# A change to a kernel

A Trainium2 kernel in raw Bass. Each change is traced through the code before it is run; then its result is given, and at the end why.

## The inputs

From the reference program:

~~~python
D_MODEL = 1024
BATCH = 1
SEQ = 256
DEPTH = 2
HEAD_DIM = 64
NSA_HEADS = 8
NSA_GROUPS = 2
CMP_BLOCK = 32
CMP_STRIDE = 16
CMP_HIDDEN = 256
SEL_BLOCK = 64
SEL_TOPK = 8
NSA_WINDOW = 512
SWA_HEADS = 8
SWA_GROUPS = 2
SWA_WINDOW = 128
FOX_HEADS = 8
FOX_GATE_BIAS = 3.0
Q_BLOCK = 128
REL_BUCKETS = 32
REL_MAX_DIST = 128
D_FF = 2816
N_BRANCH = 3
LN_EPS = 1e-5
DN_ALPHA = (2 * DEPTH) ** 0.25
DN_BETA = (8 * DEPTH) ** -0.25
W_A = NSA_HEADS * HEAD_DIM
KV_A = NSA_GROUPS * HEAD_DIM
W_B = SWA_HEADS * HEAD_DIM
KV_B = SWA_GROUPS * HEAD_DIM
W_C = FOX_HEADS * HEAD_DIM
D_IN = W_A + 6 * KV_A + 3 * NSA_HEADS + W_B + 2 * KV_B + 3 * W_C + FOX_HEADS
N_MIXERS = 2
SSD_D_INNER = 2 * D_MODEL
SSD_HEAD_DIM = 64
SSD_N_HEADS = SSD_D_INNER // SSD_HEAD_DIM
SSD_N_GROUPS = 4
SSD_HEADS_PER_GROUP = SSD_N_HEADS // SSD_N_GROUPS
SSD_D_STATE = 128
SSD_D_CONV = 4
SSD_CHUNK = 128
SSD_CONV_DIM = SSD_D_INNER + 2 * SSD_N_GROUPS * SSD_D_STATE
ATT_HEAD_DIM = 64
ROPE_THETA = 500000.0
def setup_inputs(seed=0):
    out = dict(first_inputs(seed))
    for name, value in second_inputs(seed + 1).items():
        if name != "x":
            out[name + "_2"] = value
    return out
def setup_inputs(seed=0):
    import zlib
    import numpy as np
    out = dict(_drawn_inputs(seed))
    spreads = {}
    factors = {'cmp_pe_k': 28.302,
     'cmp_pe_v': 5.167,
     'swa_sinks': 7.675,
     'fox_b_f': 39.64,
     'b_gate': 51.826,
     'ssd_conv_b_2': 3.151,
     'ssd_d_2': 30.103,
     'ssd_norm_w_2': 5.033,
     'moe_b_router_group_2': 18.366,
     'moe_b_router_expert_2': 6.492}
    for name, (base, spread) in spreads.items():
        noise = np.random.default_rng([zlib.crc32(name.encode()), seed]).standard_normal(out[name].shape)
        drawn = base * np.exp(spread * noise) if base else spread * noise
        out[name] = jnp.asarray(drawn.astype(out[name].dtype))
    for name, factor in factors.items():
        out[name] = (out[name] * factor).astype(out[name].dtype)
    return out
~~~

## The kernel

This version passes the check below. Parts that the changes do not touch are left out, as marked.

~~~python
from contextlib import ExitStack, contextmanager
import numpy as np
import concourse.bass as bass
from concourse import mybir
F32 = mybir.dt.float32
F32R = mybir.dt.float32r
I32 = mybir.dt.int32
ALU = mybir.AluOpType
ACT = mybir.ActivationFunctionType
AX = mybir.AxisListType.X
P = 128
D = 1024
S = 256
KT = D // P
TT = S // P
DEPTH = 2
HD = 64
SCALE = HD ** -0.5
NEG = -1e30
D_FF = 2816
CHUNK = 256
# ... lines 22 to 25 left out
NC_CMP = 15
RING = 8
EXTRA = 4
TURN = RING + EXTRA
# ... lines 30 to 32 left out
UNITS = 3
UNIT = SLOT // 2
ARENA = 14192
# ... lines 36 to 41 left out
SLOTS = 64
class Signal:
    def __init__(self, sem, credit=0):
        self.sem = sem
        self.base = credit
        self.issued = credit
    def one(self):
        self.issued += 1
        return 1
    def at(self, n):
        return self.base + n
class Chain:
    def __init__(self, sem):
        self.sem = sem
# ... lines 56 to 60 left out
class WeightStream:
# ... lines 62 to 65 left out
        self.used = used
# ... lines 67 to 69 left out
        self.before = []
        self.key = []
        self.last = [None] * RING
        self.total = [0] * (RING + EXTRA)
        self.release = {}
# ... lines 75 to 77 left out
    def slot(self, pos):
        return self.piece(self.key[pos])
    def enter(self, key, loads):
        pos = len(self.loads)
# ... lines 82 to 89 left out
    def add(self, *loads):
        return self.enter(len(self.loads) % RING, loads)
    def direct(self, *loads):
        pos = self.add(*loads)
# ... lines 94 to 97 left out
        self.release[pos] = (self.used, self.used_total)
# ... lines 99 to 101 left out
    def turns(self, source, n):
# ... lines 103 to 105 left out
        for i in range(n):
            for q in range(TURN):
                pos = self.enter(q, (source(q, 0),) if i == 0 else ())
# ... lines 109 to 111 left out
        for q in range(RING):
            pos = p0 + (n - 1) * TURN + q
# ... lines 114 to 116 left out
    def issue(self, sp, upto):
        for pos in range(self.issued, min(upto, len(self.loads))):
            if self.before[pos] is not None and self.loads[pos]:
                sem, value = self.release[self.before[pos]]
                sp.wait_ge(sem, value)
            for into, src in self.loads[pos]:
                sp.dma_start(into(self.slot(pos)), src).then_inc(self.landed[self.key[pos]], 16)
        self.issued = max(self.issued, upto)
    def ready(self, eng, pos):
        eng.wait_ge(self.landed[self.key[pos]], self.value[pos])
class Units:
# ... lines 128 to 130 left out
        self.split = split
        self.done = done
        self.all = []
        self.parts = None
        self.limit = 0
    def add(self, pos, cut, shape, last=False):
        n = len(self.all)
        self.all.append((pos, cut, shape))
        if last:
            self.stream.release[pos] = (self.split, n + 1)
        return n
# ... lines 142 to 147 left out
    def both(self, n):
        return [self.part(n, which) for which in range(2)]
    def upper(self, act, n):
        if n >= self.limit:
            return
        pos, cut, _ = self.all[n]
        self.stream.ready(act, pos)
        if n >= UNITS:
            act.wait_ge(self.done, n - UNITS + 1)
        act.activation(self.part(n, 0), cut(self.stream.slot(pos)), ACT.Copy).then_inc(self.upper_done, 1)
    def lower(self, dve, n):
        if n >= self.limit:
            return
        pos, cut, _ = self.all[n]
        dve.wait_ge(self.upper_done, n + 1)
        dve.tensor_tensor(self.part(n, 1), cut(self.stream.slot(pos)), self.part(n, 0).bitcast(F32), ALU.subtract).then_inc(self.split, 1)
# ... lines 164 to 167 left out
def rows2(ap):
    return ap.rearrange("p (k n) -> p k n", k=2)
# ... lines 170 to 175 left out
def row_unit(j):
    return (lambda v: rows2(v)[:, j, :]), (D,)
def column_units(c, pos):
# ... lines 179 to 184 stand in the diff
    rows = c.units.all[n][2][1]
    pe.wait_ge(c.units.split, n + 1)
    for k in range(KT):
        if fresh and k % 4 == 0:
            pe.wait_ge(c.x_parts.sem, c.x_parts.at(k // 4 - 1))
        for of_w, of_x in PARTS:
            m = pe.matmul(out[0:rows, :], w[of_w][:, k, :], c.xTp[of_x][:, k, :], start=(k == 0 and (of_w, of_x) == PARTS[0]),
                          stop=(k == KT - 1 and (of_w, of_x) == PARTS[-1]))
    m.then_inc(c.units.done, 1)
def value_products(c, pe, units, bank):
    for j, n in enumerate(units):
        w = c.units.both(n)
        pe.wait_ge(c.units.split, n + 1)
        for t in range(TT):
            for k in range(4):
                for of_w, of_x in PARTS:
                    m = pe.matmul(bank[:, t * S:(t + 1) * S], c.xTp[of_x][:, 4 * j + k, t * P:(t + 1) * P], w[of_w][:, k, :],
# ... lines 202 to 207 stand in the diff
    return rows2, w[r0:r0 + 2 * P, :].rearrange("(k p) n -> p k n", p=P)
class DenseCounts:
# ... lines 210 to 220 left out
        def sem(name):
            return c.counted(f"packed_{name}_{l}").sem
# ... lines 223 to 237 left out
class HeadCounts:
    def __init__(self, c):
        def sem(name):
            return c.counted(f"pairs_{name}")
# ... lines 242 to 252 left out
        self.merged = sem("branch_tiles_merged")
        self.cmp_scores = sem("compressed_scores_in_psum")
        self.cmp_logits = sem("compressed_logits")
        self.cmp_exps = sem("compressed_exponentials")
# ... lines 257 to 262 stand in the diff
        self.split = c.counted("router_parts_ready")
        self.ps = c.counted("router_logits_in_psum")
        self.kept = c.counted("router_logits_kept")
class ProjCounts:
    def __init__(self, c):
        def sem(name):
            return c.counted(f"mix_{name}")
# ... lines 270 to 272 left out
        self.v_ps = sem("value_rows_in_psum")
        self.v_rows = sem("value_rows_kept")
# ... lines 275 to 284 left out
class Core:
    def __init__(self, nc, ctx, a, out):
# ... lines 287 to 291 left out
        def sb(name, shape, dtype=F32):
            return ctx.enter_context(nc.sbuf_tensor(name, shape, dtype))
        self.ring = sb("ring", [P, RING, SLOT])
        self.x = sb("x_rows", [P, TT, D])
        self.xTp = [sb(f"xT_{part}", [P, KT, S], F32R) for part in ("upper", "lower")]
# ... lines 297 to 308 left out
        self.ps = ctx.enter_context(nc.psum_tensor("ps", [P, 8, 512], F32))
        self.scratch = nc.dram_tensor("bias_scratch", [16, 512], F32, kind="Internal").ap()
        self.over = ctx.enter_context(nc.sbuf_tensor("slots_overrun", [1, 1], I32))
        self.lent = 0
# ... lines 313 to 326 left out
        self.acc = self.counted("first_tokens_accumulated")
# ... lines 328 to 339 left out
        self.mix = self.counted("mixer_rows_ready")
# ... lines 341 to 349 left out
        self.proj = ProjCounts(self)
# ... lines 351 to 357 left out
        used = ctx.enter_context(nc.semaphore("weights_used"))
# ... lines 359 to 361 left out
        self.units = Units(self.stream, *unit_sems)
# ... lines 363 to 367 left out
    def open_units(self):
        self.units_scope = ExitStack()
        self.units.parts = self.units_scope.enter_context(self.nc.sbuf_tensor(f"weight_parts_{self.lent}", [P, UNITS, 2, UNIT], F32R))
    def close_units(self):
        self.units_scope.close()
    def open_arena(self, size=ARENA):
        self.arena_scope = ExitStack()
        self.arena = self.arena_scope.enter_context(self.nc.sbuf_tensor(f"arena_{self.lent}", [P, size], F32))
        self.arena_size = size
        self.taken = 0
    def close_arena(self):
        self.arena_scope.close()
        self.lent += 1
# ... lines 381 to 384 left out
    def beside_arena(self, name, words):
        self.close_arena()
        with self.nc.sbuf_tensor(f"{name}_{self.lent}", [P, words], F32R) as rounded:
            self.open_arena(ARENA - words)
# ... lines 389 to 394 stand in the diff
        return s
    def barrier(self):
# ... lines 397 to 415 left out
def setup_stage(c):
    nc, a, ps, block = c.nc, c.a, c.ps, c.block
# ... lines 418 to 446 left out
    def _(act):
        for n in range(UNITS):
            if n == 1:
                for t in range(TT):
                    act.wait_ge(c.setup_pe.sem, t + 1)
                    act.activation(c.xTp[0][:, :, t * P:(t + 1) * P], ps[:, 2 * t:2 * t + 2, :].rearrange("p b (k n) -> p (b k) n", k=4),
                                   ACT.Copy).then_inc(c.xT_hi.sem, c.xT_hi.one())
# ... lines 454 to 492 left out
def flip_bias_stage(c):
# ... lines 494 to 512 left out
    def _(act):
        for h in range(1, N_TILES, 2):
            act.wait_ge(c.aux_pe.sem, c.aux_pe.at(h + 1))
            act.activation(bias_tile(c, h), c.ps[:, h % 8, 0:S], ACT.Copy, scale=1 / SCALE).then_inc(c.aux_act.sem, c.aux_act.one())
    c.next_stage()
class FfnPlan:
    def __init__(self, c, w1, w2):
        s = c.stream
        self.units = []
        for n in range(D_FF // CHUNK):
            gate, up = s.add(col_piece(w1, n * CHUNK)), s.add(col_piece(w1, D_FF + n * CHUNK))
# ... lines 524 to 527 left out
def ffn_stage(c, plan, load_norm, load_first=None):
    ps, s, block = c.ps, c.stream, c.block
# ... lines 530 to 532 left out
    with ExitStack() as scope:
        def sb(name, shape, dtype=F32R):
            return scope.enter_context(c.nc.sbuf_tensor(f"{name}_{c.lent}", shape, dtype))
        h_parts = [sb(f"hidden_{part}", [P, 2, S]) for part in ("upper", "lower")]
# ... lines 537 to 547 left out
        def _(pe):
# ... lines 549 to 554 left out
            def down(n, half, t):
                u = U[6 * n + 4 + half]
                w = c.units.both(u)
                if t == 0:
                    pe.wait_ge(c.units.split, u + 1)
                    pe.wait_ge(c.h_full.sem, c.h_full.at(2 * n + half + 1))
                for cols in range(2):
                    for of_w, of_h in PARTS:
                        mm = pe.matmul(ps[:, 2 * t + cols, :], h_parts[of_h][:, half, t * P:(t + 1) * P], w[of_w][:, cols * 512:(cols + 1) * 512],
# ... lines 564 to 611 left out
    done = [(c.acc.sem, c.acc.issued), (c.units.done, U[-1] + 1)]
    c.next_stage()
    return done, [U[-2] + UNITS, U[-1] + UNITS]
def norm_loader(c, gamma, beta):
    def load(act):
        act.dma_start(c.norm[:, 0, :], gamma.partition_broadcast(P)).then_inc(c.norm_loaded.sem, 16)
        act.dma_start(c.norm[:, 1, :], beta.partition_broadcast(P)).then_inc(c.norm_loaded.sem, 16)
        c.norm_loaded.issued += 32
    return load
def norm_stage(c, weight, done, last=False, lead=(), upto=0):
    nc, ps, block = c.nc, c.ps, c.block
# ... lines 623 to 649 left out
        def variance(t):
            for h in range(2):
                ins = dve.bn_stats(stats[:, t, h, :], c.x[:, t, h * 512:(h + 1) * 512])
            ch.link(dve, ins)
            ch.link(dve, dve.bn_aggr(mv[:, t, :], stats[:, t, :, :].rearrange("p h n -> p (h n)")))
            dve.tensor_scalar(st[:, t, 0:1], mv[:, t, 1:2], LN_EPS / weight ** 2, None, ALU.add).then_inc(c.stat.sem, c.stat.one())
# ... lines 656 to 666 left out
        def lower(n):
            t, h = n % 2, n // 2
            if h == 0:
                dve.wait_ge(c.xT_dve.sem, c.xT_dve.at(t + 1))
            dve.wait_ge(c.xT_hi.sem, c.xT_hi.at(n + 1))
            ins = dve.tensor_tensor(half(c.xTp[1], t, h), half(xT, t, h), half(c.xTp[0], t, h).bitcast(F32), ALU.subtract)
            if t == 1:
                ins.then_inc(c.x_parts.sem, c.x_parts.one())
# ... lines 675 to 700 left out
        def normed(t):
            act.wait_ge(c.stat.sem, c.stat.at(t + 1))
            act.activation(st[:, t, 1:2], st[:, t, 0:1], ACT.Sqrt).then_inc(c.std.sem, c.std.one())
            act.wait_ge(c.rstd.sem, c.rstd.at(t + 1))
            act.activation(c.x[:, t, :], c.x[:, t, :], ACT.Identity, scale=st[:, t, 2:3], bias=st[:, t, 3:4]
                           ).then_inc(c.x_new.sem, c.x_new.one())
# ... lines 707 to 712 left out
        def upper(n):
            t, h = n % 2, n // 2
            sig = (c.xT_dve, c.xT_act)[h]
            act.wait_ge(sig.sem, sig.at(t + 1))
            act.activation(half(c.xTp[0], t, h), half(xT, t, h), ACT.Copy).then_inc(c.xT_hi.sem, c.xT_hi.one())
# ... lines 718 to 771 left out
def attention_stage(c, units, raw, nm, lsum, before=None):
    nc, ps, s = c.nc, c.ps, c.stream
# ... lines 774 to 788 left out
    if True:
        block = c.block
        @block.tensor
        def _(pe):
            keep_clock(c, pe, CLOCK_START)
            for step in range(n + 3):
# ... lines 795 to 817 left out
                if 0 <= u < n:
# ... lines 819 to 823 left out
                    for slot, k0, col in blocks(u):
                        last = seen[slot] + 1 == sum(1 for b in blocks(u) if b[0] == slot)
# ... lines 826 to 878 left out
def transpose_mix(c, rows, outT, n):
# ... lines 880 to 888 left out
    def scalar(act):
        for g in range(n // 2):
            act.wait_ge(c.mixT_ps.sem, c.mixT_ps.at(g + 1))
            act.activation(outT[:, 2 * g:2 * g + 2, :], c.ps[:, 4 + g % 4, :].rearrange("p (f n) -> p f n", f=2),
                           ACT.Copy).then_inc(c.mixT.sem, c.mixT.one())
    return tensor, scalar
class MixPlan:
    def __init__(self, c, l):
# ... lines 897 to 919 left out
        self.gate = [n for i in range(12) for n in column_units(c, s.add(col_piece(a["w_gate"][l], CHUNK * i)))]
        def head_pairs(w, r):
            def part(g):
                return (lambda v: rows2(v)[HD * g:HD * g + HD, :, :]), w[4 * HD * g + P * r:4 * HD * g + P * (r + 1), :].rearrange("(k p) n -> p k n", p=HD)
# ... lines 924 to 930 stand in the diff
    b = {}
    spare = c.E[:, 17 * S:17 * 384]
# ... lines 933 to 970 left out
def mix_projection_stage(c, plan, b, l):
    nc, s, a, ps, block = c.nc, c.stream, c.a, c.ps, c.block
    K = c.proj
# ... lines 974 to 978 left out
    COMPRESS, DECAYS, TURN, CLOSE = 5, 6, 7, 9
    units = [plan.cmp, [plan.gf]] + plan.kv + plan.pairs + plan.kc + plan.vc
    s.release[plan.cw2] = (K.cmp_ps.sem, K.cmp_ps.at(3))
# ... lines 982 to 995 left out
    def _(pe):
        def turned_values(i):
            pe.wait_ge(K.kv_kept.sem, K.kv_kept.at(2 * i + 2))
            if i:
                pe.wait_ge(K.v_rows.sem, K.v_rows.at(i))
            for t in range(TT):
                m = pe.transpose(ps[:, 3, t * P:(t + 1) * P], b["vT"][i][:, t * P:(t + 1) * P], c.ident[:, :])
            m.then_inc(K.v_ps.sem, K.v_ps.one())
        def compress():
            pe.wait_ge(K.blocks.sem, K.blocks.at(1))
            for m in range(16):
                for v in range(2):
                    if m % 8 == 0:
                        s.ready(pe, plan.cw1[m // 8][v])
                    mm = pe.matmul(ps[64 * v:64 * v + 2 * NC_CMP, v, 0:CHUNK], zc[:, v, m, :], cols8(s.slot(plan.cw1[m // 8][v]))[:, m % 8, :],
                                   start=(m == 0), stop=(m == 15))
            mm.then_inc(K.cmp_ps.sem, K.cmp_ps.one())
        def decays():
            pe.wait_ge(K.log_f.sem, K.log_f.at(2))
            for t in range(TT):
                mm = pe.matmul(ps[0:72, 2, 0:S], b["lf"][:, t, :], c.tri[:, t, :], start=(t == 0), stop=(t == 1))
                if t == 0:
                    mm.then_inc(s.used, 4)
            mm.then_inc(K.decay_ps.sem, K.decay_ps.one())
        def turn_compressed():
            pe.wait_ge(K.cmp_hidden.sem, K.cmp_hidden.at(1))
            for v in range(2):
                r = slice(64 * v, 64 * v + 2 * NC_CMP)
                for j in range(2):
                    mm = pe.transpose(ps[:, v, j * 32:j * 32 + 2 * NC_CMP], hrow[r, j * P:(j + 1) * P], c.ident[r, r])
            mm.then_inc(K.cmp_ps.sem, K.cmp_ps.one())
        def close_compressed():
# ... lines 1028 to 1035 left out
            for g in range(2):
                for j in range(2):
                    mm = pe.matmul(ps[:, 2, 64 + g * HD:64 + (g + 1) * HD], b["hidR"][:, j, g, :, :].rearrange("p k n -> p (k n)"),
                                   w2[:, 1, j, :], start=(j == 0), stop=(j == 1))
            mm.then_inc(K.cmp_ps.sem, K.cmp_ps.one())
# ... lines 1041 to 1073 left out
    def _(act):
        ch = c.act_chain
        for g in range(TILES):
# ... lines 1077 to 1085 left out
            elif KV <= g < KV + 3:
                i = g - KV
                act.activation(b["kT"][:, i, :], o[:, 0:S], ACT.Copy).then_inc(K.kv_kept.sem, K.kv_kept.one())
                act.activation(b["vT"][i], o[:, S:2 * S], ACT.Copy).then_inc(K.kv_kept.sem, K.kv_kept.one())
            elif QUERIES <= g < VALUES:
                i = g - QUERIES
                dst = b["qT"][:, 2 * i:2 * i + 2, :] if g < KEYS else b["kT"][:, 3 + 2 * (g - KEYS):5 + 2 * (g - KEYS), :]
                act.activation(dst, o.rearrange("p (j n) -> p j n", j=2), ACT.Copy).then_inc(K.kept_act.sem, K.kept_act.one())
# ... lines 1094 to 1116 left out
    def _(dve):
        ch = c.dve_chain
        for g in range(TILES):
# ... lines 1120 to 1148 left out
            if KV < g <= KV + 3:
                i = g - KV - 1
                dve.wait_ge(K.v_ps.sem, K.v_ps.at(i + 1))
                dve.tensor_copy(b["v"][:, i, :, :], ps[:, 3, 0:S].rearrange("p (t n) -> p t n", t=2)).then_inc(K.v_rows.sem, K.v_rows.one())
# ... lines 1153 to 1168 left out
class Pair:
    def __init__(self, acc, k, values, bias, first=True, last=True, cmp=False, sink=None, fox=None, gate=None):
        self.acc = acc
# ... lines 1172 to 1175 left out
        self.last = last
# ... lines 1177 to 1179 left out
        self.gate = gate
def mix_pairs(b):
# ... lines 1182 to 1184 left out
    for i in range(4):
        pairs.append(Pair(i, b["kT"][:, 0, :], grouped(0), (i, 4 + i), last=False, gate=3 * i + 1))
        pairs.append(Pair(i, b["kT"][:, 1, :], grouped(1), (i, 4 + i), first=False, cmp=True, gate=3 * i + 2))
    for i in range(4):
        pairs.append(Pair(8 + i, b["kT"][:, 3 + i, :], [lambda t, h=h: b["vc"][:, t, h * HD:(h + 1) * HD] for h in (2 * i, 2 * i + 1)],
                          (16, 16), fox=(2 * i, 2 * i + 1)))
# ... lines 1191 to 1197 stand in the diff
    N = len(pairs)
    qT, gates, mT, tmps = b["qT"], b["gates"], b["mT"], b["tmps"]
    BR_BANKS = (7, 6, 4, 5)
    def part(tile, slot):
        at, n = SLOTS_AT[slot]
        return tile[:, at:at + n]
    turns = []
    for p in pairs:
        if p.acc not in turns:
            turns.append(p.acc)
# ... lines 1208 to 1214 stand in the diff
        def _(sp):
            s.issue(sp, plan.end + AHEAD)
        @block.tensor
        def _(pe):
            owed = [0]
# ... lines 1220 to 1282 left out
            def gate_half(i):
                m, half = i // 2, i % 2
                n = plan.gate[m]
                if half == 0:
                    if m >= 2:
                        pe.wait_ge(K.gate_kept.sem, K.gate_kept.at(m - 1))
                    pe.wait_ge(c.units.split, n + 1)
                w = c.units.both(n)
                for k in range(4 * half, 4 * half + 4):
                    for of_w, of_x in PARTS:
                        mm = pe.matmul(ps[:, 7 - m % 2, 0:S], w[of_w][:, k, :], c.xTp[of_x][:, k, :],
                                       start=(k == 0 and (of_w, of_x) == PARTS[0]), stop=(k == KT - 1 and (of_w, of_x) == PARTS[-1]))
                if half == 1:
                    mm.then_inc(c.units.done, 1)
# ... lines 1297 to 1313 left out
            for g in range(24):
                br, f = g // 8, g % 8
# ... lines 1316 to 1320 left out
                else:
                    pe.wait_ge(K.merged.sem, K.merged.at(g - 3))
                if f == 0:
                    for pos in plan.br[br]:
                        s.ready(pe, pos)
                for k in range(4):
                    w = rows2(s.slot(plan.br[br][k // 2]))
                    mm = pe.matmul(ps[:, bank, 0:S], w[:, k % 2, f * P:(f + 1) * P], qT[:, 4 * br + k, :], start=(k == 0), stop=(k == 3))
                    if owed[0]:
                        mm.then_inc(s.used, owed[0])
# ... lines 1331 to 1359 stand in the diff
                p = pairs[n]
                for h in range(2):
# ... lines 1362 to 1388 left out
            for n in range(N):
# ... lines 1390 to 1397 left out
                if n == 1:
                    act.wait_ge(K.cmp_pt_ps.sem, K.cmp_pt_ps.at(1))
                    act.activation(b["cmp_pT"], ps[:, 2, :].rearrange("p (g n) -> p g n", g=2), ACT.Copy).then_inc(K.cmp_probsT.sem, K.cmp_probsT.one())
            act.wait_ge(K.gate_kept.sem, K.gate_kept.at(24))
            for q in range(6):
                act.activation(gates[:, 4 * q:4 * q + 4, :], gates[:, 4 * q:4 * q + 4, :], ACT.Sigmoid).then_inc(K.gates.sem, K.gates.one())
            act.wait_ge(K.br_ps.sem, K.br_ps.at(1))
# ... lines 1405 to 1410 stand in the diff
            def logits(n):
                p = pairs[n]
# ... lines 1413 to 1437 left out
            def keep(n):
                p = pairs[n]
                if p.last:
                    dve.wait_ge(K.out_ps.sem, K.out_ps.at(n + 1))
                    dve.tensor_copy(qT[:, p.acc, :], ps[:, out_bank(p), 0:S]).then_inc(K.kept.sem, K.kept.one())
            def cmp_logits():
# ... lines 1444 to 1453 left out
                dve.tensor_tensor(flat, flat, spread(b["cmp_m"], NC_CMP), ALU.subtract).then_inc(K.cmp_logits.sem, K.cmp_logits.one())
# ... lines 1455 to 1478 left out
            split = 0
            for n in range(1, N):
# ... lines 1481 to 1483 left out
                while split < 21 and 2 * split + 1 <= 3 * n - 1:
                    c.units.lower(dve, plan.gate[split] + UNITS)
                    split += 1
# ... lines 1487 to 1489 left out
                while split < 21 and 2 * split + 1 <= 3 * n:
                    c.units.lower(dve, plan.gate[split] + UNITS)
                    split += 1
            while split < 21:
                c.units.lower(dve, plan.gate[split] + UNITS)
# ... lines 1495 to 1500 stand in the diff
                if g % 4 == 0:
                    dve.wait_ge(K.gates.sem, K.gates.at(g // 4 + 1))
                out = ps[:, BR_BANKS[g % 4], 0:S]
                if br == 0:
                    dve.tensor_tensor(mT[:, f, :], out, gates[:, g, :], ALU.mult).then_inc(K.merged.sem, K.merged.one())
                else:
                    tmp = tmps[g % 2]
# ... lines 1508 to 1524 stand in the diff
        w = a["ssd_w_in_2"][0]
# ... lines 1526 to 1534 left out
        self.dt = c.units.add(dt, *narrow_unit(32), last=True)
        self.conv, self.z = [], []
        def conv_unit(n):
            self.conv.append(c.units.add((bc + x)[n // 2], *column_unit(n % 2), last=(n % 2 == 1)))
        for n in range(12):
            conv_unit(n)
        for i in range(16):
            if i < 12:
# ... lines 1543 to 1549 stand in the diff
        self.dt_kept = heads.gate_kept
        self.conv = heads.scores
        self.tap = proj.gf_kept
# ... lines 1553 to 1561 left out
        self.rows_ps = heads.merged
# ... lines 1563 to 1565 left out
        self.gated = heads.cmp_probs
        self.squares = heads.cmp_pt_ps
        self.sq_ps = heads.cmp_probsT
# ... lines 1569 to 1579 stand in the diff
    c.etaken = 0
    PG, PAIRS, TILES = 4, 16, 24
    rows_pending = c.rows_pending
    zT = c.take(16 * S).rearrange("p (i n) -> p i n", i=16)
# ... lines 1584 to 1593 left out
    csR = rounded[:, 0:384]
    pickR = rounded[:, 384:416]
# ... lines 1596 to 1601 left out
    ONCE, SUMS = 4, (4, 5)
    CB_BANKS = (2, 3, 6, 7)
# ... lines 1604 to 1610 stand in the diff
        def _(sp):
            sp.wait_ge(c.x_parts.sem, c.x_parts.at(0))
# ... lines 1613 to 1620 left out
        def _(pe):
# ... lines 1622 to 1697 left out
                    outputs(i - 1)
                gate_tile(i)
# ... lines 1700 to 1720 stand in the diff
            def conv_group(q):
                first = tile(4 * q)
                act.wait_ge(K.conv.sem, K.conv.at(4 * q + 4))
                act.activation(xbc[:, first:first + 4, :], xbc[:, first:first + 4, :], ACT.Silu).then_inc(K.conv_act.sem, K.conv_act.one())
            def deviation(g):
                act.wait_ge(K.var.sem, K.var.at(g + 1))
                act.activation(std, var, ACT.Sqrt).then_inc(K.std.sem, K.std.one())
            def gate_group(g):
                act.wait_ge(K.z.sem, K.z.at(2 * g + 2))
                act.activation(zT[:, 4 * g:4 * g + 4, :], zT[:, 4 * g:4 * g + 4, :], ACT.Silu).then_inc(K.z_act.sem, K.z_act.one())
# ... lines 1731 to 1736 stand in the diff
                i = tile(n)
                if n == 0:
# ... lines 1739 to 1742 left out
            ahead(plan.dt)
            ahead(plan.conv[0])
# ... lines 1745 to 1759 left out
            for i in range(PAIRS):
# ... lines 1761 to 1775 left out
                ins.then_inc(K.decays.sem, K.decays.one())
                if i < 12:
# ... lines 1778 to 1783 stand in the diff
                if j == 3:
                    if g:
                        deviation(g - 1)
# ... lines 1787 to 1797 stand in the diff
            def ahead(n):
                c.units.lower(dve, n + UNITS)
# ... lines 1800 to 1813 left out
            def gated(g):
                dve.wait_ge(K.z_act.sem, K.z_act.at(g + 1))
                dve.wait_ge(K.y.sem, K.y.at(4 * g + 4))
                dve.tensor_tensor(zT[:, 4 * g:4 * g + 4, :], zT[:, 4 * g:4 * g + 4, :], xbc[:, 4 * g:4 * g + 4, :], ALU.mult).then_inc(K.gated.sem, K.gated.one())
            def variance(g):
                dve.wait_ge(K.sq_ps.sem, K.sq_ps.at(g + 1))
                if g:
                    dve.wait_ge(K.std.sem, K.std.at(g))
                dve.tensor_scalar(var, ps[:, SQ_BANK, 0:S], 1.0 / 512, 1e-5, ALU.mult, ALU.add).then_inc(K.var.sem, K.var.one())
            def normed(g):
                dve.wait_ge(K.std.sem, K.std.at(g + 1))
                if g:
                    dve.wait_ge(K.normed.sem, K.normed.at(g))
                ch.link(dve, dve.reciprocal(rstd, std))
# ... lines 1828 to 1833 stand in the diff
            dve.wait_ge(c.x_parts.sem, c.x_parts.at(0))
            dve.tensor_tensor(pickR[0:64, :], c.ident[0:64, 0:32], c.ident[0:64, 32:64], ALU.add)
            ahead(plan.dt)
            dve.wait_ge(c.units.done, plan.dt + 1)
            dve.tensor_copy(dtT[0:32, :], ps[0:32, ONCE, 0:S]).then_inc(K.dt_kept.sem, K.dt_kept.one())
            ahead(plan.conv[0])
# ... lines 1840 to 1871 left out
            for i in range(PAIRS):
# ... lines 1873 to 1888 left out
                if i < 12:
                    ahead(plan.conv[12 + i])
                if j == 1 and g:
                    gated(g - 1)
                if j == 3 and g:
# ... lines 1894 to 1905 stand in the diff
def every(v, first, step):
    return v[:, first:first + step * (P - 1) + 1:step]
class MoePlan:
    def __init__(self, c, l):
        s, a = c.stream, c.a
        s.align(RING - 1)
        self.router = s.direct(((lambda v: cols8(v)[:, :, 0:4]), a["moe_w_router_group_2"][l].rearrange("(k p) n -> p k n", p=P)),
# ... lines 1913 to 1920 left out
        self.pos, self.used0 = s.turns(source, EXPERTS // 2)
        self.end = len(s.loads)
PAIR = 2 * SLOTS
MOE_ROUNDED = 6 * D + 4 * PAIR + 3 * S + P + 2 * KT * 36
def moe_stage(c, plan, l, load_norm):
    c.close_arena()
    c.close_units()
    with ExitStack() as scope:
        rounded = scope.enter_context(c.nc.sbuf_tensor(f"moe_rounded_{l}", [P, MOE_ROUNDED], F32R))
        c.stream.extra = scope.enter_context(c.nc.sbuf_tensor(f"moe_slots_{l}", [P, EXTRA, SLOT], F32))
        c.open_arena(ARENA + UNITS * 2 * UNIT - MOE_ROUNDED - EXTRA * SLOT)
        done = moe_programs(c, plan, l, load_norm, rounded)
# ... lines 1933 to 1936 left out
def moe_programs(c, plan, l, load_norm, rounded):
    nc, s, ps, a = c.nc, c.stream, c.ps, c.a
    K, DN, R = c.packed[l], c.dense[l], c.router
# ... lines 1940 to 1944 left out
    at = [0]
# ... lines 1946 to 1954 left out
    y_parts = [rtake(D) for _ in range(2)]
# ... lines 1956 to 1964 left out
    gate = c.take(1)
# ... lines 1966 to 1990 left out
    def over(v, t_step, n):
# ... lines 1992 to 2002 left out
    if True:
        block = c.block
        @block.sync
        def _(sp):
            sp.wait_ge(c.x_parts.sem, c.x_parts.at(0))
            s.issue(sp, p0 + TURN)
            with sp.Fori(1, TURNS) as i:
                for q in range(TURN):
                    sp.wait_ge(s.used, i * TURN + (used0 + q - TURN + 1))
# ... lines 2012 to 2015 left out
        def _(pe):
            def gather(m, half):
# ... lines 2018 to 2023 left out
                for k in range(4):
                    f = (4 * half + k) * P
                    for t in range(TT):
                        for part in range(2):
                            mm = pe.matmul(o[:, k, :], x_parts[part][:, t, f:f + P], chosen[:, t, :],
                                           start=(t == 0 and part == 0), stop=(t == 1 and part == 1))
                mm.then_inc(K.gathered, 1)
            pe.wait_ge(R.split.sem, R.split.at(1))
# ... lines 2032 to 2058 left out
            def packed():
# ... lines 2060 to 2063 left out
                def hidden(i):
                    m, e0 = i // 2, i % 2 * PAIR
                    for half in range(2):
                        pe.wait_ge(K.xe, 2 * m + half + 1)
                        for w in range(2):
                            if half == 0 and i:
                                pe.wait_ge(K.y[w], i)
                            for k in range(4):
                                for e in range(2):
# ... lines 2073 to 2075 left out
                                    mm = pe.matmul(ps[e * SLOTS:(e + 1) * SLOTS, 7 - w, :], xe[m % 2][:, 4 * half + k, e0 + e * SLOTS:e0 + (e + 1) * SLOTS],
# ... lines 2077 to 2080 left out
                def scatter(i):
# ... lines 2082 to 2085 left out
                    for half in range(2):
                        pe.wait_ge(K.y[half], i + 1)
                        for t in range(TT):
                            for part in range(2):
                                mm = pe.matmul(ps[:, 2 * t + half, :], back[:, t * P:(t + 1) * P], y_parts[part][:, half * 512:(half + 1) * 512],
# ... lines 2091 to 2238 left out
            def lower_rows(t):
                dve.wait_ge(c.aux_act.sem, c.aux_act.at(t + 1))
                dve.tensor_tensor(x_parts[1][:, t, :].rearrange("p (h k n) -> p h k n", h=2, k=4),
                                  c.x[:, t, :].rearrange("p (h n k) -> p h k n", h=2, k=4),
                                  x_parts[0][:, t, :].bitcast(F32).rearrange("p (h k n) -> p h k n", h=2, k=4), ALU.subtract).then_inc(c.x_split.sem, c.x_split.one())
# ... lines 2244 to 2354 left out
    done = [(c.acc.sem, c.acc.at(t + 1)) for t in range(TT)]
# ... lines 2356 to 2367 left out
def dilated_mixer(c, plan, load_norm):
    nc, s, ps, a = c.nc, c.stream, c.ps, c.a
# ... lines 2370 to 2394 left out
    if True:
# ... lines 2396 to 2416 left out
        def _(act):
            for g, units in enumerate(plan.qkv):
# ... lines 2419 to 2426 left out
                act.activation(dst, src, ACT.Copy).then_inc(c.by_act.sem, c.by_act.one())
# ... lines 2428 to 2469 left out
    units = []
# ... lines 2471 to 2487 left out
    s.release[plan.out[1]] = (c.acc.sem, c.acc.at(2))
    c.barrier()
    if True:
# ... lines 2491 to 2495 left out
        def _(dve):
# ... lines 2497 to 2518 left out
            dve.tensor_tensor(hr, hr, raw[:, 8:16, :, :], ALU.add).then_inc(c.mix.sem, c.mix.one())
# ... lines 2520 to 2526 left out
        def _(pe):
            pe.wait_ge(c.mix.sem, c.mix.at(1))
            tensor(pe)
            pe.wait_ge(c.mixT.sem, c.mixT.at(2))
            for r in range(2):
                s.ready(pe, plan.out[r])
                wo = rows2(s.slot(plan.out[r]))
                for order in ([(kk, t) for kk in range(2) for t in range(TT)] if r < 1 else [(kk, t) for t in range(TT) for kk in range(2)]):
                    kk, t = order
# ... lines 2536 to 2539 left out
                    if r == 1 and kk == 1:
                        m.then_inc(c.acc.sem, c.acc.one())
                if r == 0:
                    m.then_inc(s.used, 1)
    done = [(c.acc.sem, c.acc.at(t + 1)) for t in range(TT)]
    c.next_stage()
    return done
def build(nc, a, out):
    with ExitStack() as ctx:
# ... lines 2549 to 2554 left out
        c.units.limit = len(c.units.all)
# ... lines 2556 to 2559 left out
        for l, (ffn1, mix, ffn2) in enumerate(plans):
            done, lead = ffn_stage(c, ffn1, norm_loader(c, a["ln1_g"][l], a["ln1_b"][l]), load_bias_tiles if l == 0 else None)
# ... lines 2562 to 2569 stand in the diff
        norm_stage(c, 1.0, done)
        done = moe_stage(c, moe0, 0, norm_loader(c, a["ln_g_2"][0, 1], a["ln_b_2"][0, 1]))
        first = c.units.limit
        c.units.limit = len(c.units.all)
        norm_stage(c, 1.0, done, lead=[first, first + 1, first + 2])
        done = dilated_mixer(c, dil, norm_loader(c, a["ln_g_2"][1, 0], a["ln_b_2"][1, 0]))
        norm_stage(c, 1.0, done)
        done = moe_stage(c, moe1, 1, norm_loader(c, a["ln_g_2"][1, 1], a["ln_b_2"][1, 1]))
        norm_stage(c, 1.0, done, last=True)
# ... lines 2579 to 2646 left out
~~~

## The check

Each version is built for the chip and then run in the instruction-level simulator with its race detector on. The run must end, and the outputs must be finite and agree with the reference within bounds. A version can fail by a data race, a semaphore race, a deadlock, NaN or inf, wrong values, a read of memory that it has not written, or a refusal by the build. The simulator fills memory that was never written with NaN and refuses most reads of bytes that still belong to an earlier tile.

## Change 1, to the kernel above

~~~diff
--- before.py
+++ after.py
@@ -179,6 +179,8 @@
     return [c.units.add(pos, *column_unit(j), last=(j == 1)) for j in range(2)]
 def depth_units(c, pos):
     return [c.units.add(pos, *depth_unit(j), last=(j == 1)) for j in range(2)]
+def row_units(c, pos):
+    return [c.units.add(pos, *row_unit(j), last=(j == 1)) for j in range(2)]
 PARTS = ((0, 0), (1, 0), (0, 1))
 def feature_products(c, pe, n, out, fresh=False):
     w = c.units.both(n)
@@ -202,6 +204,14 @@
                                   start=(j == 0 and t == 0 and k == 0 and (of_w, of_x) == PARTS[0]),
                                   stop=(j == 1 and t == 1 and k == 3 and (of_w, of_x) == PARTS[-1]))
         m.then_inc(c.units.done, 1)
+def row_products(c, pe, n, parts, k, t, ends):
+    w = c.units.both(n)
+    pe.wait_ge(c.units.split, n + 1)
+    for half in range(2):
+        for of_w, of_y in PARTS:
+            m = pe.matmul(c.ps[:, 2 * t + half, :], parts[of_y][:, k, t * P:(t + 1) * P], w[of_w][:, half * 512:(half + 1) * 512],
+                          start=(k == 0 and (of_w, of_y) == PARTS[0]), stop=(k == ends and (of_w, of_y) == PARTS[-1]))
+    return m
 def col_piece(w, c0, n=CHUNK):
     return (lambda s: cols8(s)[:, :, 0:n]), w[:, c0:c0 + n].rearrange("(k p) n -> p k n", p=P)
 def row_piece(w, r0):
@@ -257,6 +267,8 @@
         self.cmp_probs = sem("compressed_probs")
         self.cmp_pt_ps = sem("compressed_probs_transposed_in_psum")
         self.cmp_probsT = sem("compressed_probs_transposed")
+        self.m_upper = sem("merged_upper_parts_ready")
+        self.m_lower = sem("merged_lower_parts_ready")
 class RouterCounts:
     def __init__(self, c):
         self.hi = c.counted("router_upper_part_ready")
@@ -389,6 +401,13 @@
             yield rounded
             self.close_arena()
         self.open_arena()
+    def over_arena(self, words):
+        size = self.arena_size
+        self.close_arena()
+        with self.nc.sbuf_tensor(f"rounded_in_arena_{self.lent}", [P, words], F32R) as rounded:
+            pass
+        self.open_arena(size)
+        return rounded
     def counted(self, name, credit=0):
         s = Signal(self.ctx.enter_context(self.nc.semaphore(name)), credit)
         self.counts.append(s)
@@ -924,7 +943,7 @@
             return s.direct(part(0), part(1))
         self.br = [[head_pairs(a["w_br_a"][l], r) for r in range(2)], [head_pairs(a["w_br_b"][l], r) for r in range(2)],
                    [s.direct(row_piece(a["w_br_c"][l], r * 2 * P)) for r in range(2)]]
-        self.out = [(s.direct if r < 3 else s.add)(row_piece(a["w_out"][l], r * 2 * P)) for r in range(4)]
+        self.out = [n for r in range(4) for n in row_units(c, s.add(row_piece(a["w_out"][l], r * 2 * P)))]
         self.end = len(s.loads)
 def mix_buffers(c):
     c.taken = 0
@@ -1191,7 +1210,7 @@
     return pairs
 SLOTS_AT = ((0, S), (S, P))
 KEYS_CMP = (NC_CMP, 7)
-def heads_stage(c, plan, b, l, load_norm):
+def heads_stage(c, plan, b, l, load_norm, rounded):
     nc, s, ps = c.nc, c.stream, c.ps
     K = c.heads
     pairs = mix_pairs(b)
@@ -1208,7 +1227,7 @@
     def out_bank(p):
         return 4 + turns.index(p.acc) % 2
     P_ = c.proj
-    s.release[plan.out[3]] = (c.acc.sem, c.acc.at(2))
+    m_parts = [rounded[:, at:at + 8 * S].rearrange("p (f n) -> p f n", f=8) for at in (0, 12 * S)]
     if True:
         block = c.block
         @block.sync
@@ -1331,29 +1350,19 @@
                         owed[0] = 0
                 mm.then_inc(K.br_ps.sem, K.br_ps.one())
                 owed[0] = 2 * (f == 7)
-            pe.wait_ge(K.merged.sem, K.merged.at(24))
-            def out_product(r, kk, t, half):
-                k = 2 * r + kk
-                w = rows2(s.slot(plan.out[r]))
-                mm = pe.matmul(ps[:, 2 * t + half, :], mT[:, k, t * P:(t + 1) * P],
-                               w[:, kk, half * 512:(half + 1) * 512], start=(k == 0), stop=(k == 7))
-                if owed[0]:
-                    mm.then_inc(s.used, owed[0])
-                    owed[0] = 0
-                return mm
-            for r in range(3):
-                s.ready(pe, plan.out[r])
-                for kk in range(2):
-                    for t in range(TT):
-                        for half in range(2):
-                            mm = out_product(r, kk, t, half)
-                mm.then_inc(s.used, 1)
-            s.ready(pe, plan.out[3])
+            for k, n in enumerate(plan.out):
+                pe.wait_ge(K.m_lower.sem, K.m_lower.at(k // 2 + 1))
+                for t in range(TT if k < 6 else 0):
+                    m = row_products(c, pe, n, m_parts, k, t, 7)
+                if k < 6:
+                    m.then_inc(c.units.done, 1)
             for t in range(TT):
-                for kk in range(2):
-                    for half in range(2):
-                        mm = out_product(3, kk, t, half)
-                mm.then_inc(c.acc.sem, c.acc.one())
+                for k in (6, 7):
+                    m = row_products(c, pe, plan.out[k], m_parts, k, t, 7)
+                    if t == 1:
+                        m.then_inc(c.units.done, 1)
+                if t == 0:
+                    m.then_inc(c.acc.sem, c.acc.one())
         @block.scalar
         def _(act):
             def exps(n):
@@ -1405,6 +1414,11 @@
             load_norm(act)
             for m in range(21, 24):
                 c.units.upper(act, plan.gate[m] + UNITS)
+            for q in range(4):
+                act.wait_ge(K.merged.sem, K.merged.at(18 + 2 * q))
+                act.activation(m_parts[0][:, 2 * q:2 * q + 2, :], mT[:, 2 * q:2 * q + 2, :], ACT.Copy).then_inc(K.m_upper.sem, K.m_upper.one())
+            for n in plan.out[0:6]:
+                c.units.upper(act, n + UNITS)
         @block.vector
         def _(dve):
             ch = c.dve_chain
@@ -1495,6 +1509,10 @@
                 split += 1
             keep(N - 2)
             keep(N - 1)
+            def m_lower(q):
+                dve.wait_ge(K.m_upper.sem, K.m_upper.at(q + 1))
+                v = mT[:, 2 * q:2 * q + 2, :]
+                dve.tensor_tensor(m_parts[1][:, 2 * q:2 * q + 2, :], v, m_parts[0][:, 2 * q:2 * q + 2, :].bitcast(F32), ALU.subtract).then_inc(K.m_lower.sem, K.m_lower.one())
             for g in range(24):
                 br, f = g // 8, g % 8
                 dve.wait_ge(K.br_ps.sem, K.br_ps.at(g + 1))
@@ -1508,17 +1526,23 @@
                     dve.wait_ge(K.merged.sem, K.merged.at(g - 1))
                     ch.link(dve, dve.tensor_tensor(tmp, out, gates[:, g, :], ALU.mult))
                     dve.tensor_tensor(mT[:, f, :], mT[:, f, :], tmp, ALU.add).then_inc(K.merged.sem, K.merged.one())
-            for m in range(21, 24):
-                c.units.lower(dve, plan.gate[m] + UNITS)
-    done = [(c.acc.sem, c.acc.at(t + 1)) for t in range(TT)]
+                if g in (10, 12, 14):
+                    c.units.lower(dve, plan.gate[16 + g // 2] + UNITS)
+                if g >= 19 and g % 2 == 1:
+                    m_lower((g - 19) // 2)
+            m_lower(3)
+            for n in plan.out[0:6]:
+                c.units.lower(dve, n + UNITS)
+    done = [(c.acc.sem, c.acc.at(1)), (c.units.done, plan.out[-1] + 1)]
     c.next_stage()
-    return done
+    return done, [plan.out[-2] + UNITS, plan.out[-1] + UNITS]
 def spread(v, n):
     return bass.AP(v.tensor, v.offset, list(v.ap) + [[0, n]])
 def token_mix(c, plan, l, load_norm):
+    rounded = c.over_arena(20 * S)
     b = mix_buffers(c)
     mix_projection_stage(c, plan, b, l)
-    return heads_stage(c, plan, b, l, load_norm)
+    return heads_stage(c, plan, b, l, load_norm, rounded)
 class SsdPlan:
     def __init__(self, c):
         s, a = c.stream, c.a
@@ -1543,7 +1567,7 @@
                 conv_unit(12 + i)
             self.z.append(c.units.add(z[i // 2], *column_unit(i % 2), last=(i % 2 == 1)))
         self.proj_end = len(s.loads)
-        self.out = [(s.direct if r < 7 else s.add)(row_piece(a["ssd_w_out_2"][0], r * 2 * P)) for r in range(8)]
+        self.out = [n for r in range(8) for n in row_units(c, s.add(row_piece(a["ssd_w_out_2"][0], r * 2 * P)))]
         self.end = len(s.loads)
 class SsdCounts:
     def __init__(self, heads, proj):
@@ -1569,11 +1593,13 @@
         self.var = proj.kept_act
         self.std = proj.kept_dve
         self.normed = proj.kv_kept
+        self.y_upper = proj.v_ps
+        self.y_lower = proj.v_rows
 ROUNDED = 384 + 32
 def ssd_mixer(c, plan, load_norm):
     with c.beside_arena("ssd_rounded", ROUNDED) as rounded:
-        return ssd_programs(c, plan, load_norm, rounded)
-def ssd_programs(c, plan, load_norm, rounded):
+        return ssd_programs(c, plan, load_norm, rounded, c.over_arena(32 * S))
+def ssd_programs(c, plan, load_norm, rounded, over):
     nc, s, ps, a = c.nc, c.stream, c.ps, c.a
     K = c.ssd
     c.taken = 0
@@ -1604,7 +1630,7 @@
     Z_BANK, ROWS_BANK, Y_BANK, SQ_BANK = 2, 3, 6, 7
     def tile(n):
         return 16 + n if n < 8 else n - 8
-    s.release[plan.out[7]] = (c.acc.sem, c.acc.at(2))
+    y_parts = [over[:, at:at + 16 * S].rearrange("p (i n) -> p i n", i=16) for at in (16 * S, 0)]
     if True:
         block = c.block
         @block.sync
@@ -1700,21 +1726,21 @@
             outputs(PAIRS - 1)
             pe.wait_ge(K.conv.sem, K.conv.at(TILES))
             pe.wait_ge(K.z.sem, K.z.at(8))
-            for r in range(8):
-                if r == 4:
+            for k, n in enumerate(plan.out):
+                if k == 4:
                     square_sums(3)
-                pe.wait_ge(K.normed.sem, K.normed.at(r // 2 + 1))
-                s.ready(pe, plan.out[r])
-                for order in ([(kk, t) for kk in range(2) for t in range(TT)] if r < 7 else [(kk, t) for t in range(TT) for kk in range(2)]):
-                    kk, t = order
-                    k = 2 * r + kk
-                    for half in range(2):
-                        m = pe.matmul(ps[:, 2 * t + half, :], zT[:, k, t * P:(t + 1) * P],
-                                      rows2(s.slot(plan.out[r]))[:, kk, half * 512:(half + 1) * 512], start=(k == 0), stop=(k == 15))
-                    if r == 7 and kk == 1:
-                        m.then_inc(c.acc.sem, c.acc.one())
-                if r < 7:
-                    m.then_inc(s.used, 1)
+                pe.wait_ge(K.y_lower.sem, K.y_lower.at(k // 4 + 1))
+                for t in range(TT if k < 14 else 0):
+                    m = row_products(c, pe, n, y_parts, k, t, 15)
+                if k < 14:
+                    m.then_inc(c.units.done, 1)
+            for t in range(TT):
+                for k in (14, 15):
+                    m = row_products(c, pe, plan.out[k], y_parts, k, t, 15)
+                    if t == 1:
+                        m.then_inc(c.units.done, 1)
+                if t == 0:
+                    m.then_inc(c.acc.sem, c.acc.one())
         @block.scalar
         def _(act):
             ch = c.act_chain
@@ -1731,6 +1757,9 @@
             def squares(g):
                 act.wait_ge(K.gated.sem, K.gated.at(g + 1))
                 act.activation(xbc[:, 4 * g:4 * g + 4, :], zT[:, 4 * g:4 * g + 4, :], ACT.Square).then_inc(K.squares.sem, K.squares.one())
+            def upper_rows(g):
+                act.wait_ge(K.normed.sem, K.normed.at(g + 1))
+                act.activation(y_parts[0][:, 4 * g:4 * g + 4, :], zT[:, 4 * g:4 * g + 4, :], ACT.Copy).then_inc(K.y_upper.sem, K.y_upper.one())
             def ahead(n):
                 c.units.upper(act, n + UNITS)
             def first_tap(n):
@@ -1778,6 +1807,8 @@
                     ahead(plan.conv[12 + i])
                 if j == 2 and g:
                     squares(g - 1)
+                if i in (9, 13):
+                    upper_rows(g - 2)
                 if i % 2 == 1:
                     act.wait_ge(c.units.done, plan.z[i] + 1)
                     act.activation(zT[:, i - 1:i + 1, :], ps[:, Z_BANK, :].rearrange("p (j n) -> p j n", j=2), ACT.Copy).then_inc(K.z.sem, K.z.one())
@@ -1787,11 +1818,18 @@
                     if g < 3:
                         conv_group(g + 3)
                     gate_group(g)
+            ahead(plan.z[15])
             squares(3)
-            deviation(3)
+            upper_rows(2)
             if rows_pending:
                 act.wait_ge(c.rows.sem, c.rows.issued)
             load_norm(act)
+            for k in range(13):
+                ahead(plan.out[k])
+                if k == 3:
+                    deviation(3)
+                if k == 5:
+                    upper_rows(3)
         @block.vector
         def _(dve):
             ch = c.dve_chain
@@ -1828,6 +1866,10 @@
                 for k in range(4 * g, 4 * g + 4):
                     ins = dve.scalar_tensor_tensor(zT[:, k, :], zT[:, k, :], norm_w[:, k:k + 1], rstd, ALU.mult, ALU.mult)
                 ins.then_inc(K.normed.sem, K.normed.one())
+            def lower_rows(g):
+                dve.wait_ge(K.y_upper.sem, K.y_upper.at(g + 1))
+                v = zT[:, 4 * g:4 * g + 4, :]
+                dve.tensor_tensor(y_parts[1][:, 4 * g:4 * g + 4, :], v, y_parts[0][:, 4 * g:4 * g + 4, :].bitcast(F32), ALU.subtract).then_inc(K.y_lower.sem, K.y_lower.one())
             def output(i):
                 dve.wait_ge(K.y_ps.sem, K.y_ps.at(i + 1))
                 dve.scalar_tensor_tensor(xbc[:, i, :], xbc[:, i, :], dskip[:, i:i + 1], ps[:, Y_BANK, 0:S], ALU.mult, ALU.add).then_inc(K.y.sem, K.y.one())
@@ -1894,12 +1936,23 @@
                     variance(g - 1)
                 if j == 0 and g >= 2:
                     normed(g - 2)
+                if i in (10, 14):
+                    lower_rows(g - 2)
             output(PAIRS - 1)
+            gated(3)
+            ahead(plan.z[15])
             normed(2)
-            gated(3)
-            variance(3)
-            normed(3)
-    done = [(c.acc.sem, c.acc.at(t + 1)) for t in range(TT)]
+            for k in range(13):
+                ahead(plan.out[k])
+                if k == 0:
+                    lower_rows(2)
+                if k == 3:
+                    variance(3)
+                if k == 4:
+                    normed(3)
+                if k == 5:
+                    lower_rows(3)
+    done = [(c.acc.sem, c.acc.at(1)), (c.units.done, plan.out[-1] + 1)]
     c.small.issued += 48
     c.next_stage()
     return done
@@ -2562,8 +2615,8 @@
             norm_stage(c, 0.5, done, lead=lead)
             if l == 0:
                 flip_bias_stage(c)
-            done = token_mix(c, mix, l, norm_loader(c, a["ln2_g"][l], a["ln2_b"][l]))
-            norm_stage(c, 1.0, done)
+            done, lead = token_mix(c, mix, l, norm_loader(c, a["ln2_g"][l], a["ln2_b"][l]))
+            norm_stage(c, 1.0, done, lead=lead)
             done, lead = ffn_stage(c, ffn2, norm_loader(c, a["ln3_g"][l], a["ln3_b"][l]))
             norm_stage(c, 0.5, done, lead=lead)
         done = ssd_mixer(c, ssd, norm_loader(c, a["ln_g_2"][0, 0], a["ln_b_2"][0, 0]))
~~~

### Trace

1. Hunks in order.
 - `row_units`: two units per row piece, with the stream release set on the second.
 - `row_products`: three-part F32R matmuls into banks `2*t+half` (0 to 3); it waits on `units.split`.
 - `HeadCounts`: two new counted semaphores, `m_upper` and `m_lower`.
 - `over_arena`: a F32R tensor whose scope closes before the arena reopens on the same space.
 - `MixPlan.out`: four pieces, formerly three `direct` and one `add`, now all `add`, giving eight units.
 - `heads_stage`: takes `rounded`; `m_parts` sit at words 0 and 12*S; the release of `plan.out[3]` is dropped.
 - Heads PE tail: the `out_product` block is removed and a unit loop put in its place.
 - Heads ACT and DVE: upper and lower parts of `mT`; the split of gate units 21 to 23 moves into the merge loop; `lead` is returned.
 - SSD: the same conversion with 16 units, `y_parts` over the arena, and reordered tails on ACT and DVE.
 - `build`: passes `lead` to `norm_stage`.

2. Unit numbering in heads. ACT lifts `plan.gate[m] + UNITS` for m = 21..23, which are out units 0, 1, 2 if out follows the 24 gate units, as the plan adds them. `plan.out[0:6]` plus 3 gives out 3..7 and then the first unit after the mix. The returned lead gives the next two. No unit is skipped or split twice.

3. DVE in the merge loop. At g = 10, 12, 14 the index `16 + g // 2` is 21, 22, 23. Each lower waits on `upper_done`; ACT issues those uppers after the sigmoids, `br_ps.at(1)` and `load_norm`, none of which needs g = 10. No cycle forms here.

4. Parts of `mT`. ACT trip q waits for `merged.at(18 + 2 * q)`: 18, 20, 22, 24. Tiles 2q and 2q+1 get their last branch at g = 16+2q and 17+2q, whose counts are 17+2q and 18+2q, so the value is exact. DVE calls `m_lower` 0, 1, 2 at g = 19, 21, 23 and 3 after the loop, each time after the merge it needs. PE waits `m_lower.at(k // 2 + 1)`: k = 0 needs 1, k = 7 needs 4. This ordering holds.

5. PSUM banks of the out products. They start once `m_lower` is 1, while DVE still reads branch tiles from `BR_BANKS = (7, 6, 4, 5)`. The new output banks are 0 to 3, so the early start does not touch a bank under merge. The Trainium skill's PSUM page makes the collision unit bank and quadrant, so disjoint banks suffice.

6. The waits and increments that go with the removed PE block. It held `pe.wait_ge(K.merged.sem, K.merged.at(24))` (replaced by step 4), `s.ready` waits (now in `upper`), three `mm.then_inc(s.used, 1)`, two `mm.then_inc(c.acc.sem, c.acc.one())` (now one, with `c.units.done` for the second tile), and inside `out_product`: `if owed[0]: mm.then_inc(s.used, owed[0])`. What pays this last one now?

7. The owed count by hand. After each g the kept line sets `owed[0] = 2 * (f == 7)`.
 - g = 7: owed 2, paid by the first matmul of g = 8, for `plan.br[0]`.
 - g = 15: owed 2, paid at g = 16, for `plan.br[1]`.
 - g = 23: owed 2, for `plan.br[2]`. There is no g = 24. The old payer was the first `out_product`. The new loop calls `row_products`, which has no `s.used` increment, and its results only go to `c.units.done` and `c.acc`.
 So `s.used` ends the stage two lower against the pieces it must release.

8. Does the expected total drop as well? Moving three out pieces from `direct` to `add` takes three from `used_total`, matching the three removed increments of 1. The two `plan.br[2]` pieces are still `s.direct(row_piece(a["w_br_c"]...))`, and `direct` sets `self.release[pos] = (self.used, self.used_total)`. Their counts stay in the total while their increments are gone. With V the total after the second of them, the releases are V-1 and V, and the semaphore stops at V-2. The line that raises `used_total` is left out; the old tail paid exactly one per direct out piece, which fits one per direct piece.

9. Who waits on it? With `add` entering at `len(self.loads) % RING` and RING = 8, let `plan.br[2]` be positions p and p+1. Out takes p+2..p+5, ffn2 starts at p+6, and p+8 reuses the slot of p. `issue` does `sem, value = self.release[self.before[pos]]; sp.wait_ge(sem, value)`, so the sync engine waits for V-1 at V-2. ffn2 has 11 chunks with at least gate and up pieces each, so p+8 lies well inside it.

10. Can a later increment rescue it? The ffn pieces are released by unit splits. The printed increments of `s.used` belong to mixer stages whose own weights the same sync queue must load after p+8, such as `decays` in layer 1. The queue is blocked before those, so the ffn2 units never land, ACT waits in `stream.ready` and PE in `units.split`. All wait for ever.

11. SSD tail. `ahead(plan.out[k])` for k = 0..12 reaches out 3..15. PE k = 4..7 needs `y_lower` 2 from i = 14, k = 8 needs `lower_rows(2)` at DVE k = 0, and k = 12 needs `lower_rows(3)` at DVE k = 5. `deviation(3)` on ACT at k = 3 meets `variance(3)` on DVE at k = 3, and `square_sums(3)` precedes k = 4 on PE. This chain closes without a cycle.

12. The alias in `over_arena`. `m_parts` cover words 0..8S and 12S..20S of the arena; which mixer buffers lie there is in left-out lines of `mix_buffers`, so no fault is claimed. The F32R tensors are written by ACT and DVE in SBUF and read by PE, which are legal operands.

13. Weighing. The lost increment of 2 on `s.used` in layer 0's heads stage does not depend on timing and stops the weight queue in the following ffn stage. The alias stays open but shows no printed fault. The forecast is a hang before any output is completed.

Verdict before the run: it deadlocks (chance of passing: 4 in 100).

### Result

The version deadlocked.

~~~text
DeadlockException: Deadlock detected!
simulate(): machine quiescent with 17 timeline(s) still parked — deadlock:
  core 0 I-3458: parked on SemWait { wait: SyncWait { sync_type: semaphore, id: 232, ant_name: Some("weights_used"), wait_mode: sem_ge_imm, wait_value: Some(9), wait_reg: None }, receive_overhead_ns: 0 }
  core 0 I-5654: parked on SemWait { wait: SyncWait { sync_type: semaphore, id: 234, ant_name: Some("weight_parts_ready"), wait_mode: sem_ge_imm, wait_value: Some(133), wait_reg: None }, receive_overhead_ns: 8 }
  core 0 I-5765: parked on SemWait { wait: SyncWait { sync_type: semaphore, id: 234, ant_name: Some("weight_parts_ready"), wait_mode: sem_ge_imm, wait_value: Some(132), wait_reg: None }, receive_overhead_ns: 12 }
  core 0 I-7098: parked on SemWait { wait: SyncWait { sync_type: semaphore, id: 225, ant_name: Some("weights_landed_5"), wait_mode: sem_ge_imm, wait_value: Some(208), wait_reg: None }, receive_overhead_ns: 4 }
  core 0 I-7361: parked on SemWait { wait: SyncWait { sync_type: semaphore, id: 233, ant_name: Some("weight_upper_parts_ready"), wait_mode: sem_ge_imm, wait_value: Some(132), wait_reg: None }, receive_overhead_ns: 7 }
[cut]
~~~

## Trying a fix

Steps 7 to 9 found it. The `weights_used` wait for 9 is step 8's V-1: `decays` pays 4 and two branch payments add 4, so the count stops at 8. The printed message is cut. The first output row tile must pay `owed[0]`, after the last read of `plan.br[2]`.

~~~diff
--- before.py
+++ after.py
@@ -1355,4 +1355,7 @@
                 for t in range(TT if k < 6 else 0):
                     m = row_products(c, pe, n, m_parts, k, t, 7)
+                    if owed[0]:
+                        m.then_inc(s.used, owed[0])
+                        owed[0] = 0
                 if k < 6:
                     m.then_inc(c.units.done, 1)
~~~

The last matmul of k = 0, t = 0 carries no other increment and follows every branch product on the tensor queue, so it can raise `weights_used` from 8 to 10. Output unit 0 does not need the pieces waiting on that count, so no cycle forms. The remaining risk is a fault further on, in the arena aliases or the rewritten SSD tail, which this deadlock hid; the printed waits there appear to close. Chance of passing: 84 in 100.

The patched version passed the check.

The run confirms that the lost payment was the whole of what this check found; the patched version was not run on a chip. The patch cures the fault: `s.used` gains the missing 2 and nothing of the change is taken back. "must pay" is too strong: a later output matmul that carries no increment of its own, such as the last one of k = 1, t = 0, could carry the payment as well, since the output pieces are loaded before the blocked one. The payment now waits for `m_lower` 1 and the first output unit's split.

## Why change 1 failed

The rule comes from the code: every `direct` piece must be paid on `s.used`, by an increment ordered after its last read. In the earlier kernel the first `out_product`, on the same tensor queue as the branch products, made the payment for `plan.br[2]`. A chip would hang too, since the increment is absent from the program; not run there.

The trace in hindsight. The forecast was right. Steps 7 to 9 decided it. One clause of step 10 is too wide: "the ffn2 units never land". By step 9's numbering the first two ffn2 pieces, p+6 and p+7, are issued before the blocked p+8, and by this count their slots are released at 7 and 8, which are paid; the pieces from p+8 on do not land. Step 1 also misnames one move, "the split of gate units 21 to 23": the moved calls pass `plan.gate[m] + UNITS`, which are the output units 0 to 2 that step 2 names. Steps 8 and 9 inferred from left-out lines how `used_total` and `before` are set; the reported wait agrees with both. Step 12 left the overlay of `m_parts` on mixer buffers open; the patched version keeps it, so this check finds no fault there. The same holds for the SSD order closed in step 11.

To carry over. When a loop defers a semaphore increment to the next instruction, and a change replaces the code after the loop, check who pays the debt of the last trip and whether the release counts still include it.
